# A change to a kernel

A Trainium2 kernel in raw Bass. Each change is traced through the code before it is run; then its result is given, and at the end why.

## The inputs

From the reference program:

~~~python
D_MODEL = 2048
BATCH = 1
SEQ = 256
DEPTH = 2
GRID_W = 64
D_MIX = D_MODEL
N_MIXERS = 4
D_GROUP = D_MIX // N_MIXERS
HEAD_DIM = 64
N_NA_HEADS = D_GROUP // HEAD_DIM
N_RET_HEADS = D_GROUP // HEAD_DIM
N_FFT_GROUPS = 4
FFT_GROUP_DIM = D_GROUP // N_FFT_GROUPS
NA_KH_MAX = 8
NA_KW = 16
RET_CHUNK = 128
CONV_WIDTH = 31
ROPE_BASE = 10000.0
EPS = 1e-6
N_IN_PIECES = 13
D_IN = N_IN_PIECES * D_GROUP
CTX_LEN = 256
N_MIXERS_2 = 2
N_POOL_LAYERS = (DEPTH + N_MIXERS_2 - 1) // N_MIXERS_2
N_MLA_LAYERS = DEPTH // N_MIXERS_2
POOL_WIDTH = D_MODEL
POOL_GROUPS = 4
POOL_GROUP_DIM = POOL_WIDTH // POOL_GROUPS
POOL_WINDOWS = (2, 4, 8, 16)
MLA_HEADS = 16
Q_LORA_RANK = 512
KV_LORA_RANK = 512
QK_NOPE_DIM = 128
QK_ROPE_DIM = 64
V_HEAD_DIM = 128
MLA_WIDTH = MLA_HEADS * V_HEAD_DIM
MLA_IN_WIDTH = Q_LORA_RANK + KV_LORA_RANK + QK_ROPE_DIM + MLA_WIDTH
MLA_SCALE = (QK_NOPE_DIM + QK_ROPE_DIM) ** -0.5
Q_BLOCK = 128
NORM_EPS = 1e-6
_drawn_inputs = setup_inputs
def setup_inputs(seed=0):
    out = dict(first_inputs(seed))
    for name, value in second_inputs(seed + 1).items():
        if name != "x":
            out[name + "_2"] = value
    return out
def setup_inputs(seed=0):
    import zlib
    import numpy as np
    out = dict(_drawn_inputs(seed))
    spreads = {}
    factors = {'norm_g': 8.0,
     'b_ada': 5.537,
     'na_rel_bias': 8.0,
     'conv_b': 8.0,
     'conv_ln_g': 8.0,
     'conv_ln_b': 8.0,
     'final_g': 29.602,
     'ada_b_2': 11.691,
     'pool_b_grp_2': 42.521,
     'mla_q_norm_2': 10.513,
     'post_norm_2': 3.232,
     'pool_scale_2': 4.172,
     'mla_kv_norm_2': 3.258}
    for name, (base, spread) in spreads.items():
        noise = np.random.default_rng([zlib.crc32(name.encode()), seed]).standard_normal(out[name].shape)
        drawn = base * np.exp(spread * noise) if base else spread * noise
        out[name] = __import__('jax').numpy.asarray(drawn.astype(out[name].dtype))
    for name, factor in factors.items():
        out[name] = (out[name] * factor).astype(out[name].dtype)
    return out
~~~

## The kernel

This version passes the check below. Parts that the changes do not touch are left out, as marked.

~~~python
from contextlib import ExitStack
import numpy as np
import concourse.bass as bass
from concourse import mybir
F32 = mybir.dt.float32
F32R = mybir.dt.float32r
ALU = mybir.AluOpType
ACT = mybir.ActivationFunctionType
AX_X = mybir.AxisListType.X
ds = bass.ds
P = 128
D = 2048
KT = D // P
SEQ = 256
TT = SEQ // P
DEPTH = 2
GRP = 512
NCH = GRP // P
# ... lines 19 to 28 left out
RING = 4
SLOT_K = 2
BLK = KT // SLOT_K
# ... lines 32 to 48 left out
ADA_AT = [4] * 8 + [3, 3, 3, 3, 2, 2] + [3, 3, 2, 2, 2, 2, 2] + [2, 2, 2, 2, 2, 3, 3] + [3, 3, 3, 3, 2, 2] + [0]
ADA_FIRST = [sum(ADA_AT[:t]) for t in range(len(ADA_AT))]
ADA_END = [t for t in range(1, STEPS) if ADA_FIRST[t] % ADA_SLOTS == 0 and ADA_FIRST[t] > ADA_FIRST[t - 1]]
X_OUT_AT = [ADA_FIRST[OUT_STEP + 3] + 2, ADA_FIRST[OUT_STEP + 5] + 2]
assert len(ADA_AT) == STEPS and sum(ADA_AT) == 6 * ADA_SLOTS and len(ADA_END) == 6
OUT_ORDER = [2, 3, 4, 5, 0, 1, 6, 7]
COLS = {}
NCOL = 0
for name_, n_ in [("c", 16), ("c2", 16), ("cctx", 16), ("norm_g", 32), ("pre", 32), ("b_ada", 192),
                  ("final_g", 16), ("post", 32), ("conv_b", 8), ("ln_g", 8), ("ln_b", 8), ("conv_w", 248),
                  ("b_grp", 16), ("p_scale", 16), ("q_norm", 4), ("kv_norm", 4), ("logit", 32)]:
    COLS[name_] = NCOL
    NCOL += n_
CUR = {}
CURW = 0
for name_, base_, per_, shift_, n_ in [("conv_w", "conv_w", 124, 0, 124), ("conv_b", "conv_b", 4, 0, 4),
                                       ("ln_g", "ln_g", 4, 0, 4), ("ln_b", "ln_b", 4, 0, 4),
                                       ("b_gate", "b_ada", 48, 32, 16), ("b_next", "b_ada", 48, 48, 32),
                                       ("norm_next", "norm_g", 16, 16, 16), ("lgam", None, 16, 0, 16),
                                       ("c_next", None, 16, 0, 16)]:
    CUR[name_] = (CURW, base_, per_, shift_, n_)
    CURW += n_
CTX = 256
ALL = SEQ + CTX
AT = ALL // P
POOL_WINDOWS = (2, 4, 8, 16)
MLA_HEADS = 16
PAIRS = MLA_HEADS // 2
NOPE, ROPE, VD = 128, 64, 128
LORA = 512
UQ_W = 2 * (NOPE + ROPE)
UKV_W = 2 * (NOPE + VD)
MLA_SCALE = float((NOPE + ROPE) ** -0.5)
POOL_STAGES = [s for g in range(4) for s in (("u", g, 8, 6), ("gate", g, 8, 8), ("grp", g, 2, 2))]
# ... lines 83 to 88 stand in the diff
MLA_OUT0 = PAIR0 + 4 * PAIRS
ADA_POOL0 = (4 + 6 * DEPTH) * ADA_SLOTS
ADA_MLA0 = ADA_POOL0 + 6 * ADA_SLOTS
def shape_tables():
    f = np.float32
    t = np.arange(SEQ)
    parts = {"ident": np.eye(P)}
    ang = 2 * np.pi * ((t[:, None] * t[None, :]) % SEQ) / SEQ
    norm = 1.0 / np.sqrt(SEQ * P)
    dft = np.concatenate([np.cos(ang), np.sin(ang)], 1) * norm
    parts["dft_t"] = dft.reshape(TT, P, 512).transpose(1, 0, 2).reshape(P, -1)
    c = np.arange(P)
    angc = 2 * np.pi * ((c[:, None] * c[None, :]) % P) / P
    parts["dft_c"] = np.concatenate([np.cos(angc), -np.sin(angc)], 1)
    half = HD // 2
    inv = (f(10000.0) ** (-np.arange(half, dtype=f) / f(half))).astype(f)
    a = (np.arange(SEQ, dtype=f)[None, :] * inv[:, None]).astype(f)
    parts["rot_cos"] = np.tile(np.cos(a), (4, 1))
    parts["rot_sin"] = np.tile(np.concatenate([-np.sin(a), np.sin(a)], 0), (2, 1))
    diff = t[None, :] - t[:, None]
    parts["lag_f"] = np.maximum(diff, 0).reshape(TT, P, SEQ).transpose(1, 0, 2).reshape(P, -1)
    parts["lag_b"] = np.maximum(-diff, 0).reshape(TT, P, SEQ).transpose(1, 0, 2).reshape(P, -1)
    w = np.arange(GRID_W)
    start = np.clip(w - NA_KW // 2, 0, GRID_W - NA_KW)
    rel = w[None, :] - start[:, None]
    parts["mask"] = np.tile(np.where((rel >= 0) & (rel < NA_KW), 0.0, MASKED), (2, 1))
    b = np.zeros((P, P))
    b[:64, :64] = b[64:, 64:] = 1.0 / HD
    parts["head_mean"] = b
    return pack(parts)
def pack(parts):
    at, off = {}, 0
    for k, v in parts.items():
        at[k] = (off, v.shape[1])
        off += v.shape[1]
    return at, np.ascontiguousarray(np.concatenate(list(parts.values()), 1).astype(np.float32))
# ... lines 125 to 150 left out
def program(nc, x, w_in, w_small, w_out, ada_w, cols_d, rel_d, tab_d, ctx_in, pool_in, pool_grp, pool_out, mla_in,
# ... lines 152 to 154 left out
    with ExitStack() as ctx:
# ... lines 156 to 159 left out
        w_raw = sb("w_raw", [P, RING, SLOT_K * 512])
        wh = sb("wh", [P, RING, SLOT_K * 512], F32R)
        wl = sb("wl", [P, RING, SLOT_K * 512], F32R)
# ... lines 163 to 193 left out
        bh = sb("bh", [P, KT, ALL], F32R)
        bl = sb("bl", [P, KT, ALL], F32R)
        phase_p = ExitStack()
        ub = sb("ub", [P, AT, 512], where=phase_p)
        ph = sb("ph", [P, NCH, ALL], F32R, where=phase_p)
        pl = sb("pl", [P, NCH, ALL], F32R, where=phase_p)
        ptab = sb("ptab", [P, 4 * TT * SEQ], where=phase_p)
# ... lines 201 to 238 left out
        ob = xb[:, :].rearrange("p (k t) -> p k t", k=KT)
# ... lines 240 to 253 left out
        dg2, rows2 = ptab[:, 0:1024], ptab[:, 1024:2048]
        dgm, rowm = (a[:, :, :].rearrange("p a n -> p (a n)") for a in (vb, ada_acc))
        turn_b = lambda n: vb[:, 1, 0:512] if n else ub[:, 2, :]
        st = small
        def uq_parts(r):
            raw = w_raw[:, r, 0:SLOT_K * UQ_W].rearrange("p (k h n) -> p k h n", k=SLOT_K, h=2)
            hl_ = [a[:, r, 0:SLOT_K * UQ_W].rearrange("p (k n) -> p k n", k=SLOT_K) for a in (wh, wl)]
# ... lines 261 to 263 left out
        ps = ctx.enter_context(nc.psum_tensor("ps", [P, 8, 512], F32))
        def bank(i, n=1):
            return ps[:, i:i + n, :].rearrange("p b n -> p (b n)")
        w_landed = [sem(f"w_landed{r}") for r in range(RING)]
        w_hi, w_lo, w_used = sem("w_hi"), sem("w_lo"), sem("w_used")
# ... lines 269 to 301 left out
        fin_x, stored = sem("fin_x"), sem("stored")
        b_in, b_ssq, b_var, b_std, b_rstd, b_xn, b_T, b_ht, b_hi, b_lo = (
            sem("b_" + n) for n in ("in", "ssq", "var", "std", "rstd", "xn", "T", "ht", "hi", "lo"))
        p_u, p_ps, p_hi, p_lo, p_gate, p_grp, p_ohi, p_olo, p_y, p_sc = (
            sem("p_" + n) for n in ("u", "ps", "hi", "lo", "gate", "grp", "ohi", "olo", "y", "sc"))
# ... lines 307 to 315 left out
        KR0 = MLA0 + 16
# ... lines 317 to 329 left out
        def layer_slots():
            for _, piece, _ in PIECES:
                for s in range(BLK):
                    yield "in", piece * GRP, s
            for m in range(2):
                for s in range(NCH // SLOT_K):
# ... lines 336 to 340 left out
        def _(sp):
# ... lines 342 to 347 left out
            with sp.Fori(0, DEPTH) as l:
                for g, (kind, at, s) in enumerate(layer_slots()):
                    if not (at == 0 and s == 0 and kind != "small"):
                        sp.wait_ge(w_lo, l * SLOTS_A + g + 1)
                    if kind == "in":
                        src = w_in_v[:, ds(l, 1), SLOT_K * s:SLOT_K * s + SLOT_K, at:at + GRP]
                    elif kind == "small":
                        src = small_v[:, ds(l, 1), NCH * at + SLOT_K * s:NCH * at + SLOT_K * s + SLOT_K, :]
                    else:
                        src = out_v[:, ds(l, 1), SLOT_K * s:SLOT_K * s + SLOT_K, at:at + GRP]
                    dst = w_raw[:, g % RING, :].rearrange("p (o k n) -> p o k n", k=SLOT_K, o=1)
# ... lines 359 to 364 left out
            def load(g, src, width=512, k=SLOT_K):
# ... lines 366 to 371 left out
            g = POOL0
            for kind, i, n, _ in POOL_STAGES:
                for s in range(n):
                    k = slice(SLOT_K * s, SLOT_K * s + SLOT_K)
                    at = i * GRP + (D if kind == "gate" else 0)
                    load(g, pgr[i, :, k, :] if kind == "grp" else (pout if kind == "out" else pin)[:, k, at:at + GRP])
                    g += 1
            for kind, i, n, _ in MLA_STAGES:
                for s in range(n):
                    k = slice(SLOT_K * s, SLOT_K * s + SLOT_K)
# ... lines 382 to 392 left out
            with sp.Fori(0, PAIRS) as p:
                for i in range(4):
# ... lines 395 to 398 left out
                    dst = w_raw[:, r, 0:SLOT_K * w].rearrange("p (k n) -> p k n", k=SLOT_K)
                    sp.dma_start(dst, src[:, 2 * s:2 * s + 2, ds(p * w, w)]).then_inc(w_landed[r], 16)
            g = MLA_OUT0
            for q in range(4):
                for s in range(BLK):
                    load(g, mout[:, SLOT_K * s:SLOT_K * s + SLOT_K, q * GRP:(q + 1) * GRP])
                    g += 1
        @block.gpsimd
        def _(pool):
            pool.memset(ones[:, :], 1.0).then_inc(set_up, 1)
            pool.memset(ada_acc[:, :, :], 0.0).then_inc(w_lo, RING)
            pool.memset(small[:, :], 0.0).then_inc(w_used, RING)
# ... lines 411 to 413 left out
            pool.wait_ge(w_used, RING)
# ... lines 415 to 458 left out
            pool.dma_start(ptab[:, :], pool_tab_d).then_inc(tabs_in, 16)
# ... lines 460 to 467 left out
            for q in range(4):
# ... lines 469 to 471 left out
                pool.dma_start(ub[:, 0:TT, :], save_v[:, :, a]).then_inc(t_x, 16)
                pool.dma_start(ub[:, TT:AT, :], ctx_v[:, :, a]).then_inc(t_x, 16)
# ... lines 474 to 478 left out
            pool.wait_ge(p_olo, 16)
# ... lines 480 to 487 left out
        def _(pe):
            def mm3(dst, ah, al, bh, bl, start, stop):
                pe.matmul(dst, ah, bh, start=start, stop=False, skip_group_check=True)
                pe.matmul(dst, al, bh, start=False, stop=False, skip_group_check=True)
                return pe.matmul(dst, ah, bl, start=False, stop=stop, skip_group_check=True)
            def slot(g, count, turned, bank0, k0, first, last, act_h, act_l):
                r = g % RING
                pe.wait_ge(w_lo, count + RING + 1)
                for kk in range(SLOT_K):
                    a, z = first and kk == 0, last and kk == SLOT_K - 1
# ... lines 498 to 509 left out
                mm.then_inc(w_used, 1)
# ... lines 511 to 524 left out
            with pe.Fori(0, DEPTH) as l:
# ... lines 526 to 537 left out
                def mixers(t):
                    h = t - NA0 - 2
                    if 0 <= h < HEADS:
# ... lines 541 to 544 left out
                        for kt in range(TT):
                            mm = pe.matmul(ps[lo:lo + 64, 6, 0:SEQ], nv_[:, kt, h * HD:(h + 1) * HD],
                                           ptr[:, h % 2, kt * SEQ:(kt + 1) * SEQ], start=kt == 0, stop=kt == TT - 1)
                        mm.then_inc(na_pv, 1)
                    h = t - NA0 - 1
                    if 0 <= h < HEADS:
# ... lines 551 to 553 left out
                        for kt in range(TT):
                            for i in range(TT):
                                mm = pe.transpose(ps[:, 5, kt * SEQ + i * P:kt * SEQ + (i + 1) * P],
                                                  sp_[:, h % 2, i * SEQ + kt * P:i * SEQ + (kt + 1) * P], ident)
# ... lines 558 to 578 left out
                    if 0 <= h < HEADS:
# ... lines 580 to 585 left out
                        for kt in range(TT):
                            mm = pe.matmul(ps[lo:lo + 64, 6, 0:SEQ], rv_[:, kt, h * HD:(h + 1) * HD],
                                           rp[:, h % 2, kt * SEQ:(kt + 1) * SEQ], start=kt == 0, stop=kt == TT - 1)
# ... lines 589 to 616 left out
                    if 0 <= g < NCH and (t - FFT0) % 2 == 0:
# ... lines 618 to 623 left out
                        for kt in range(TT):
                            mm = pe.matmul(ps[:, 7, :], fx[:, kt, g * P:(g + 1) * P], dft[:, kt, :],
                                           start=kt == 0, stop=kt == TT - 1)
# ... lines 627 to 646 left out
                for t in range(2 * NP_):
# ... lines 648 to 654 left out
                    for i in range(RING):
                        g = t * RING + i
                        s = g % BLK
                        if p == 0:
                            pe.wait_ge(h_lo, l * 8 + s + 1)
                        slot(g, l * SLOTS_A + g, turned, 2 * (p % 2), SLOT_K * s, s == 0, s == BLK - 1, hh, hl)
                mixers(SMALL_STEP)
                pe.wait_ge(piece_out, l * NP_ + 12)
                for i in range(RING):
# ... lines 664 to 670 left out
                        pe.wait_ge(rt_p, l * 8 + 8)
                    slot(g, l * SLOTS_A + g, True, 2 + 2 * m, SLOT_K * s, s == 0, s == 1,
                         chunks(sh if m else yh), chunks(sl if m else yl))
                for q in range(4):
                    pe.wait_ge(dg_ok, l * 4 + q + 1)
                    if q:
                        pe.wait_ge(row_ok, l * 4 + q)
                    pe.wait_ge(ada_read, l * 6 + ada_made[0])
                    pe.matmul(ps[:, 7, :], ones[:, :], diag, start=True, stop=True).then_inc(row_ps, 1)
                    if q == 0:
                        pe.wait_ge(piece_out, l * NP_ + 13)
                    elif q == 1:
                        pe.wait_ge(small_mul, l * 2 + 1)
                    else:
                        pe.wait_ge(res_ok, l * 4 + q - 1)
                    for i in range(BLK):
                        g = (OUT_STEP + 2 * q) * RING + i
                        s = OUT_ORDER[i]
                        if i == RING and OUT_STEP + 2 * q + 1 in ADA_END:
                            mixers(OUT_STEP + 2 * q + 1)
                        if q == 0:
                            pe.wait_ge(o_lo, l * 8 + i + 1)
                        slot(g, l * SLOTS_A + g, False, 2 * (q % 2), SLOT_K * s, i == 0, i == BLK - 1, hh, hl)
            for q in range(4):
                pe.wait_ge(dg_ok, 4 * DEPTH + q + 1)
                pe.wait_ge(row_ok, 4 * DEPTH + q)
                pe.matmul(ps[:, 7, :], ones[:, :], diag, start=True, stop=True).then_inc(row_ps, 1)
            def turn_x(n):
                pe.wait_ge(b_xn, n + 1)
                for k in range(KT):
                    if k >= 8:
                        pe.wait_ge(b_ht, n * KT + k - 7)
                    for t in range(AT):
# ... lines 704 to 709 stand in the diff
                for kk in range(SLOT_K):
                    a, z = first and kk == 0, last and kk == SLOT_K - 1
                    for j in range(chunks_):
                        w = slice(kk * 512 + j * P, kk * 512 + (j + 1) * P)
                        b, c = bank0 + j // per, (j % per) * n
                        mm = mm3(ps[:, b, c:c + n], wh[:, r, w], wl[:, r, w], ah[:, k0 + kk, 0:n], al[:, k0 + kk, 0:n],
                                 a and j % per == 0, z)
                mm.then_inc(w_used, 1)
            def slot_N(g, bank0, k0, first, last, ah, al, tiles_):
                r = g % RING
                pe.wait_ge(w_lo, g + RING + 1)
                for kk in range(SLOT_K):
                    w = slice(kk * 512, (kk + 1) * 512)
                    for t in range(tiles_):
                        tk = slice(t * P, (t + 1) * P)
                        mm = mm3(ps[:, bank0 + t, :], ah[:, k0 + kk, tk], al[:, k0 + kk, tk], wh[:, r, w], wl[:, r, w],
                                 first and kk == 0, last and kk == SLOT_K - 1)
                mm.then_inc(w_used, 1)
            turn_x(0)
            g = POOL0
            for kind, i, n, _ in POOL_STAGES:
                if kind == "u" and i == 0:
                    pe.wait_ge(b_ht, KT - 4)
                elif kind == "u":
                    ada_columns(15 + i, 0)
                    pe.wait_ge(ada_read, 16 + i)
                elif kind == "gate":
                    if i == 0:
                        pe.wait_ge(b_ht, KT)
# ... lines 739 to 753 stand in the diff
                    pe.wait_ge(ada_read, 20)
                elif i == 1:
                    pe.wait_ge(p_grp, 16)
                else:
                    pe.wait_ge(p_y, i - 1)
                    if i == 2:
                        ada_columns(20, 0)
                        pe.wait_ge(ada_read, 21)
                for s in range(n):
                    k0 = SLOT_K * s
                    if kind in ("u", "gate") and i == 0:
                        pe.wait_ge(b_lo, k0 + 2)
# ... lines 766 to 771 stand in the diff
                        slot_T(g, 4, k0, s == 0, s == n - 1, ph, pl, ALL)
                    else:
                        if i == 0:
                            pe.wait_ge(p_olo, s + 1)
                        slot_N(g, 4 * (i % 2), k0, s == 0, s == n - 1, bh, bl, AT)
                    g += 1
            pe.wait_ge(p_y, 3)
            ada_columns(21, 0)
            for q in range(4):
                pe.wait_ge(t_dg, q + 1)
                pe.wait_ge(p_y, 4)
                if q:
                    pe.wait_ge(t_row, q)
                for v in range(2):
                    mm = pe.matmul(ps[:, 4 + v, :], ones[:, :], dg2[:, v * 512:(v + 1) * 512], start=True, stop=True)
                mm.then_inc(t_ps, 1)
            turn_x(1)
            for kind, i, n, _ in MLA_STAGES:
                if kind == "ckv":
                    pe.wait_ge(b_ht, KT + KT - 4)
                elif kind == "cq":
                    pe.wait_ge(b_ht, KT + KT)
                elif kind == "kr":
                    ada_columns(22)
                    pe.wait_ge(ada_read, 23)
                    pe.wait_ge(m_sq, 1)
                    for c in range(NCH):
                        mm = pe.matmul(ps[:, 7, :], ones[:, :], sqb[:, c, :], start=c == 0, stop=c == NCH - 1)
                    mm.then_inc(m_ssq, 1)
                elif i == 0:
                    pe.wait_ge(m_sq, 2)
                    pe.wait_ge(m_var, 1)
                    for c in range(NCH):
                        mm = pe.matmul(ps[:, 7, 0:SEQ], ones[:, :], sqb[:, c, 0:SEQ], start=c == 0, stop=c == NCH - 1)
# ... lines 806 to 816 left out
                for s in range(n):
                    k0 = SLOT_K * s
                    if kind == "ckv":
                        pe.wait_ge(b_lo, KT + k0 + 2)
                        slot_T(g, 0, k0, s == 0, s == n - 1, bh, bl, ALL)
                    elif kind == "kr":
                        r = g % RING
                        pe.wait_ge(w_lo, g + RING + 1)
                        for kk in range(8):
                            w = slice(kk * P, (kk + 1) * P)
                            mm = mm3(ps[:, 6, :], wh[:, r, w], wl[:, r, w], bh[:, 8 * s + kk, :], bl[:, 8 * s + kk, :],
                                     s == 0 and kk == 0, s == 1 and kk == 7)
                        mm.then_inc(w_used, 1)
                    else:
                        b0 = 4 if kind == "cq" else (0, 2, 4, 0)[i]
                        slot_T(g, b0, k0, s == 0, s == n - 1, bh, bl, SEQ, per=2)
                    g += 1
            def proj_q(p, r0):
                for s in range(2):
                    r = (r0 + s) % RING
                    pe.wait_ge(w_lo, p * 4 + (PAIR0 + s + RING + 1))
                    for kk in range(SLOT_K):
# ... lines 839 to 845 left out
                    mm.then_inc(w_used, 1)
            def proj_kv(p, r0, s):
                r = (r0 + 2 + s) % RING
                pe.wait_ge(w_lo, p * 4 + (PAIR0 + 2 + s + RING + 1))
                wv = [a[:, r, :].rearrange("p (k h n) -> p k h n", k=SLOT_K, h=2) for a in (wh, wl)]
                for kk in range(SLOT_K):
# ... lines 852 to 860 left out
                mm.then_inc(w_used, 1)
# ... lines 862 to 872 left out
            def turn_p(n, h, bank0):
                pe.wait_ge(a_p, n + 1)
                for kt in range(AT):
                    for i in range(TT):
                        mm = pe.transpose(ps[:, bank0 + kt // 2, (kt % 2) * SEQ + i * P:(kt % 2) * SEQ + (i + 1) * P],
                                          pm[:, h, i * 512 + kt * P:i * 512 + (kt + 1) * P], idm)
                mm.then_inc(a_T, 1)
            def values(n, b, h, off):
                pe.wait_ge(a_pt, n + 1)
                for kt in range(AT):
                    mm = pe.matmul(ps[:, 0, off:off + SEQ], vb[:, b, kt * 256 + h * VD:kt * 256 + (h + 1) * VD],
                                   ptm[:, h, kt * SEQ:(kt + 1) * SEQ], start=kt == 0, stop=kt == AT - 1)
# ... lines 885 to 927 left out
            for q in range(4):
# ... lines 929 to 935 left out
                for s in range(BLK):
                    if q == 0:
                        pe.wait_ge(p_olo, 8 + s + 1)
                    slot_N(g, 4 + 2 * (q % 2), SLOT_K * s, s == 0, s == BLK - 1, bh, bl, TT)
                    g += 1
        @block.scalar
        def _(act):
# ... lines 943 to 954 left out
            def his(t, base, turn):
                for i in range(RING):
                    g = t * RING + i
                    act.wait_ge(w_landed[g % RING], turn * 16 + (t + 1) * 16)
                    act.wait_ge(w_used, base + g + 1)
                    act.activation(wh[:, g % RING, :], w_raw[:, g % RING, :], ACT.Copy).then_inc(w_hi, 1)
# ... lines 961 to 978 left out
            with act.Fori(0, DEPTH) as l:
                base = l * SLOTS_A
                rsqrt_std(var_ok, l + 1, small[:, 42:44], std_ok)
                for n in range(8):
                    act.wait_ge(ht_ok, l * 8 + n + 1)
                    act.activation(hh[:, 2 * n:2 * n + 2, :].rearrange("p k t -> p (k t)"), ht[:, n % 2, :],
                                   ACT.Copy).then_inc(h_hi, 1)
                def pieces_out(t):
# ... lines 987 to 989 left out
                    if name in ("na_q", "na_k", "na_v", "ret_v", "fft_x"):
# ... lines 991 to 994 left out
                        act.activation(dst, src, ACT.Copy, scale=sc).then_inc(piece_out, 1)
                    elif name in ("ret_q", "ret_k"):
# ... lines 997 to 1000 left out
                        act.activation(dst[:, :], src, ACT.Copy, scale=sc)
                        for b in range(4):
                            c = b ^ 1
                            ins = act.activation(rsw[32 * b:32 * b + 32, :], src[32 * c:32 * c + 32, :], ACT.Copy,
                                                 scale=sc)
                        ins.then_inc(piece_out, 1)
                    elif name == "cv_a":
                        act.activation(u[:, :, HALO:HALO + SEQ], src.rearrange("p (c t) -> p c t", c=NCH),
                                       ACT.Copy).then_inc(piece_out, 1)
# ... lines 1010 to 1021 left out
                def mixers(t):
                    h = t - NA0 - 2
                    if 0 <= h < HEADS and h % 2:
# ... lines 1025 to 1027 left out
                        act.activation(o[:, 4 + h // 2, :], ps[:, 6, 0:SEQ], ACT.Copy).then_inc(na_out, 1)
                    h = t - NA0 - 1
                    if 0 <= h < HEADS:
# ... lines 1031 to 1033 left out
                        act.activation(ptr[:, h % 2, :], ps[:, 5, :], ACT.Copy).then_inc(na_pt, 1)
# ... lines 1035 to 1054 left out
                    if 0 <= g < NCH and (t - FFT0) % 2 == 0:
                        act.wait_ge(ft_uv, l * NCH + g + 1)
                        act.activation(uv[:, g % 2, :], ps[:, 7, :], ACT.Copy).then_inc(ft_uv_sb, 1)
                    elif 0 <= g < NCH:
                        act.wait_ge(ft_y, l * NCH + g + 1)
                        act.activation(yh[:, g * SEQ:(g + 1) * SEQ], ps[:, 7, 0:SEQ], ACT.Copy).then_inc(ft_hi, 1)
# ... lines 1061 to 1063 left out
                    if t == LN0 + 1:
# ... lines 1065 to 1070 left out
                        act.activation(sh[:, :], yc.rearrange("p c t -> p (c t)"), ACT.Copy).then_inc(cv_hi, 1)
                for t in range(STEPS):
# ... lines 1073 to 1076 left out
                    if t in (SMALL_STEP, SMALL_STEP + 1):
                        for i in range(4):
                            n = (t - SMALL_STEP) * 4 + i
                            k = SLOT_K * OUT_ORDER[n]
# ... lines 1081 to 1084 left out
                            act.activation(hh[:, k:k + 2, :], o[:, k:k + 2, :], ACT.Copy).then_inc(o_hi, 1)
                    if t >= OUT_STEP and (t - OUT_STEP) % 2 == 0:
# ... lines 1087 to 1090 left out
                        act.activation(row, ps[:, 7, :], ACT.Copy).then_inc(row_ok, 1)
# ... lines 1092 to 1099 left out
                    act.wait_ge(b_ssq, n * 4 + q)
                for t in range(AT):
                    ins = act.activation(dst[:, t, :], x4[:, t, q * GRP:(q + 1) * GRP], ACT.Square,
                                         accum_out=small[:, 24 + 4 * t + q:25 + 4 * t + q])
                ins.then_inc(b_ssq, 1)
            rsqrt_std(var_ok, DEPTH + 1, small[:, 42:44], std_ok)
            for q in range(4):
                act.wait_ge(row_ps, 4 * DEPTH + q + 1)
                if q:
                    act.wait_ge(fin_x, q)
                act.activation(row, ps[:, 7, :], ACT.Copy).then_inc(row_ok, 1)
                if q == 1:
                    act.wait_ge(b_in, 16)
                if q:
                    squares_b(0, q - 1, ub)
            act.wait_ge(fin_x, 4)
            squares_b(0, 3, ub)
            def hi(g, n16=1):
                r = g % RING
                act.wait_ge(w_landed[r], 16 * (g // RING + n16))
                act.wait_ge(w_used, g + 1)
                act.activation(wh[:, r, :], w_raw[:, r, :], ACT.Copy).then_inc(w_hi, 1)
            def norm_tokens(n):
                rsqrt_std(b_var, n + 1, st[:, 12:16], b_std)
                for k in range(KT):
                    act.wait_ge(b_ht, n * KT + k + 1)
                    act.activation(bh[:, k, :], (ub[:, k % 2, :] if n == 0 else vb[:, 0, (k % 2) * 512:(k % 2 + 1) * 512]),
                                   ACT.Copy).then_inc(b_hi, 1)
            def y_out(n, src, dst, t0, q, tiles_):
                act.activation(dst, src, ACT.Copy).then_inc(y_copied, 1)
                act.wait_ge(y_copied, n + 1)
                for t in range(tiles_):
                    ins = act.activation(src[:, t, :], src[:, t, :], ACT.Square,
                                         accum_out=st[:, t0 + 4 * t + q:t0 + 4 * t + q + 1])
# ... lines 1134 to 1158 stand in the diff
                    y_out(q, bank4(4 * (q % 2), 4), x4[:, :, q * GRP:(q + 1) * GRP], 24, q, AT)
            g = POOL0
            for kind, i, n, _ in POOL_STAGES:
                for s in range(n):
                    hi(g)
# ... lines 1164 to 1169 stand in the diff
                act.wait_ge(t_ps, n + q + 1)
                if q:
                    act.wait_ge(t_mul, off + q * width)
                act.activation(row_, bank(4, 2) if width == 4 else ps[:, 0, :], ACT.Copy).then_inc(t_row, 1)
            rsqrt_std(p_sc, 1, st[:, 12:16], b_std)
            for q in range(4):
                tail(0, q, 4, rows2, 0)
                if q:
                    act.wait_ge(t_add, 4 * q)
                    squares_b(1, q - 1, pl)
            act.wait_ge(t_add, 16)
            squares_b(1, 3, pl)
            norm_tokens(1)
            def mla_extras(kind, i):
                if kind == "cq":
                    act.activation(ckvr, bank4(0, 4), ACT.Copy).then_inc(m_out, 1)
                    act.wait_ge(m_out, 1)
                    act.activation(sqb, ckvr, ACT.Square).then_inc(m_sq, 1)
                elif kind == "kr":
                    act.wait_ge(w_used, KR0 + RING)
                    act.activation(cqr, bank(4, 2).rearrange("p (c t) -> p c t", c=NCH), ACT.Copy).then_inc(m_out, 1)
                    rsqrt_std(m_var, 1, rs_t, m_std)
                    act.wait_ge(m_out, 2)
                    act.activation(sqb[:, :, 0:SEQ], cqr, ACT.Square).then_inc(m_sq, 1)
                    act.wait_ge(m_n, 1)
                    act.activation(kvh[:, :, :], ckvr, ACT.Copy).then_inc(m_hi, 1)
                elif kind == "g" and i == 0:
                    act.activation(krr, ps[:, 6, :], ACT.Copy).then_inc(m_out, 1)
                    rsqrt_std(m_var, 2, rs_t[:, 0:SEQ], m_std)
                    act.wait_ge(m_n, 2)
                    act.activation(cqh[:, :, :], cqr, ACT.Copy).then_inc(m_hi, 1)
                else:
                    j = i - 1
                    if j == 0:
# ... lines 1204 to 1212 left out
            act.wait_ge(w_used, PAIR0 + RING)
            mla_extras("g", 4)
            def his_pair(p, which):
                for i in which:
# ... lines 1217 to 1219 left out
                    act.wait_ge(w_used, p * 4 + (g + 1))
                    if i >= 2:
                        act.activation(wh[:, r, :], w_raw[:, r, :], ACT.Copy).then_inc(w_hi, 1)
                    else:
                        for raw, hi_, _ in uq_parts(r):
                            ins = act.activation(hi_, raw, ACT.Copy)
                        ins.then_inc(w_hi, 1)
            def q_out(p, b):
                act.wait_ge(w_used, p * 4 + (PAIR0 + 2 + RING))
                act.activation(qm[:, b, :], bank(0, 2)[:, 0:768], ACT.Copy).then_inc(a_q, 1)
            def kv_out(p, b):
                act.wait_ge(w_used, p * 4 + (PAIR0 + 4 + RING))
                act.activation(km[:, b, :], bank(4, 2), ACT.Copy)
                act.activation(vb[:, b, :], bank(6, 2), ACT.Copy).then_inc(a_k, 1)
# ... lines 1234 to 1239 left out
            def turned_out(n, h, bank0):
                act.wait_ge(a_T, n + 1)
                act.activation(ptm[:, h, :], bank(bank0, 2), ACT.Copy).then_inc(a_pt, 1)
# ... lines 1243 to 1261 left out
            def om_hi(first, last):
                for s in range(first, last):
                    act.wait_ge(a_o, 2 * s + 2)
                    act.activation(bh[:, 2 * s:2 * s + 2, 0:SEQ], om[:, 2 * s:2 * s + 2, :], ACT.Copy).then_inc(p_ohi, 1)
# ... lines 1266 to 1277 left out
            def mla_out_extras(q):
                if q == 0:
                    om_hi(PAIRS - 2, PAIRS)
                else:
                    if q == 1:
                        act.wait_ge(t_ps, 5)
                        act.activation(rowm, bank(0, 4), ACT.Copy).then_inc(t_row, 1)
                    y_out(4 + q - 1, bank4(4 + 2 * ((q - 1) % 2), 2), ym[:, :, (q - 1) * GRP:q * GRP], 40, q - 1, TT)
            for q in range(4):
                for s in range(BLK):
                    act.wait_ge(w_landed[g % RING], 16 * (g // RING + 1 + landed_twice(g)))
                    act.wait_ge(w_used, g + 1)
                    act.activation(wh[:, g % RING, :], w_raw[:, g % RING, :], ACT.Copy).then_inc(w_hi, 1)
# ... lines 1291 to 1293 left out
            act.wait_ge(w_used, g + RING)
# ... lines 1295 to 1297 left out
        def _(dve):
# ... lines 1299 to 1353 left out
            def residual(l, q):
                dve.wait_ge(w_used, l * SLOTS_A + (OUT_STEP + 2 * q + 2) * RING + RING)
# ... lines 1356 to 1366 left out
            def lo(t, i, base):
                g = t * RING + i
                dve.wait_ge(w_hi, base + g + 1)
                dve.tensor_tensor(wl[:, g % RING, :], w_raw[:, g % RING, :], wh[:, g % RING, :].bitcast(F32),
                                  ALU.subtract).then_inc(w_lo, 1)
# ... lines 1372 to 1383 left out
            with dve.Fori(0, DEPTH) as l:
# ... lines 1385 to 1399 left out
                for n in range(9):
# ... lines 1401 to 1410 left out
                    if n:
# ... lines 1412 to 1414 left out
                        dve.tensor_tensor(b, ht[:, (n - 1) % 2, :], a.bitcast(F32), ALU.subtract).then_inc(h_lo, 1)
# ... lines 1416 to 1446 left out
                def convolve(first, last):
                    for i in range(first, last):
# ... lines 1449 to 1511 left out
                def mixers_last(t):
# ... lines 1513 to 1534 left out
                    if 0 <= g < NCH and (t - FFT0) % 2:
                        dve.wait_ge(ft_hi, l * NCH + g + 1)
                        a = slice(g * SEQ, (g + 1) * SEQ)
                        dve.tensor_tensor(yl[:, a], ps[:, 7, 0:SEQ], yh[:, a].bitcast(F32),
                                          ALU.subtract).then_inc(ft_lo, 1)
                    if t == LN0 + 1:
# ... lines 1541 to 1544 left out
                        dve.tensor_tensor(sl[:, :], yc.rearrange("p c t -> p (c t)"), sh[:, :].bitcast(F32),
                                          ALU.subtract).then_inc(cv_lo, 1)
# ... lines 1547 to 1567 left out
                for t in range(STEPS):
# ... lines 1569 to 1590 left out
                    if t in (SMALL_STEP, OUT_STEP):
                        for i in range(4):
                            n = (t - SMALL_STEP) * 4 + i
                            k = SLOT_K * OUT_ORDER[n]
                            dve.wait_ge(o_hi, l * 8 + n + 1)
                            dve.tensor_tensor(hl[:, k:k + 2, :], o[:, k:k + 2, :], hh[:, k:k + 2, :].bitcast(F32),
                                              ALU.subtract).then_inc(o_lo, 1)
# ... lines 1598 to 1619 left out
            def lo_of(g, width=SLOT_K * 512):
                r = g % RING
                dve.wait_ge(w_hi, g + 1)
                dve.tensor_tensor(wl[:, r, 0:width], w_raw[:, r, 0:width], wh[:, r, 0:width].bitcast(F32),
                                  ALU.subtract).then_inc(w_lo, 1)
            def h_of(n):
                dve.wait_ge(b_ssq, n * 4 + 4)
                link(dve.tensor_reduce(st[:, 8:12], st[:, 24:40].rearrange("p (t q) -> p t q", q=4), AX_X, ALU.add))
                dve.tensor_scalar(st[:, 12:16], st[:, 8:12], 1.0 / D, EPS, ALU.mult, ALU.add).then_inc(b_var, 1)
                dve.wait_ge(b_std, 1 if n == 0 else 3)
                dve.reciprocal(st[:, 16:20], st[:, 12:16]).then_inc(b_rstd, 1)
                dve.wait_ge(b_rstd, n + 1)
                for t in range(AT):
                    ins = dve.tensor_scalar(turn_b(n)[:, t * P:(t + 1) * P], idm, st[:, 16 + t:17 + t], None, ALU.mult)
                ins.then_inc(b_xn, 1)
                dve.wait_ge(mod_ok, 6 if n == 0 else 8)
                buf = lambda k: ub[:, k % 2, :] if n == 0 else vb[:, 0, (k % 2) * 512:(k % 2 + 1) * 512]
                for k in range(KT + 1):
                    if k < KT:
                        if k >= 2:
                            dve.wait_ge(b_lo, n * KT + k - 1)
                        dve.wait_ge(b_T, n * KT + k + 1)
                        for v in range(2):
                            a = slice(v * SEQ, (v + 1) * SEQ)
                            ins = dve.tensor_scalar(buf(k)[:, a], ps[:, k % 8, a], mod[:, v, 16 + k:17 + k],
                                                    mod[:, v, k:k + 1], ALU.mult, ALU.add)
                        ins.then_inc(b_ht, 1)
                    if k:
                        dve.wait_ge(b_hi, n * KT + k)
                        dve.tensor_tensor(bl[:, k - 1, :], buf(k - 1), bh[:, k - 1, :].bitcast(F32),
                                          ALU.subtract).then_inc(b_lo, 1)
            def ada_more(n, vecs):
                if n % ADA_SLOTS:
                    dve.wait_ge(ada_used, n + ADA_RING)
                r, turn = (n - ADA_EARLY) % ADA_RING, (n - ADA_EARLY) // ADA_RING
                ada_slot(ada_raw[:, r, :], ada_landed[r], 16 * (turn + 1), n % ADA_SLOTS, vecs, csil[:, 1, :])
            dve.wait_ge(tabs_in, 32)
            h_of(0)
            def grp_out(i):
                for c in range(NCH):
                    k = 4 * i + c
                    dve.tensor_scalar(ob[:, k, :], ob[:, k, :], cl("p_scale", k), None, ALU.mult).then_inc(p_sc2, 1)
# ... lines 1662 to 1667 stand in the diff
                    if j < 2:
                        ada_result(16 + j, 2, j, cl("b_ada", 2 * 48 + 32 + 8 * j, 8), None, 0)
# ... lines 1670 to 1676 stand in the diff
                                          ALU.subtract).then_inc(p_lo, 1)
# ... lines 1678 to 1687 stand in the diff
            def stages(list_, g, a, vecs, extras):
                for kind, i, n, m in list_:
                    mid = min(3, n - 1)
                    left = m
                    for s in range(n):
                        lo_of(g)
# ... lines 1694 to 1699 stand in the diff
                                ada_more(a, vecs)
                                a += 1
                            left -= k
                return g, a
            g, a = stages(POOL_STAGES, g, a, 2, pool_extras)
            ada_result(21, 1, 1, cl("b_ada", 3 * 48 + 24, 8), cl("pre", 24, 8), 0)
            def gate_norm(n):
                m = mod[:, 0:2, 32:48]
                dve.wait_ge(ada_read, 22 if n == 0 else 24)
                dve.tensor_tensor(m, m, bc(cl("post", 16 * n, 16), 2), ALU.mult).then_inc(t_gp, 1)
                dve.wait_ge(t_gp, n + 1)
            def y_norm(n, tiles_, t0):
                dve.wait_ge(p_y, 4 * n + 4)
                link(dve.tensor_reduce(st[:, 12:12 + tiles_],
                                       st[:, t0:t0 + 4 * tiles_].rearrange("p (t q) -> p t q", q=4), AX_X, ALU.add))
                dve.tensor_scalar(st[:, 12:12 + tiles_], st[:, 12:12 + tiles_], 1.0 / D, EPS, ALU.mult,
                                  ALU.add).then_inc(p_sc, 1)
            def tail(n, q, v_count, dg, ident_, row_, y, add, width, off):
                if q:
                    dve.wait_ge(t_ps, 4 * n + q)
                for v in range(v_count):
                    for j in range(4):
                        ins = dve.tensor_scalar(dg[:, v * 512 + j * P:v * 512 + (j + 1) * P], ident_,
                                                mod[:, v, 32 + 4 * q + j:33 + 4 * q + j], None, ALU.mult)
                ins.then_inc(t_dg, 1)
                if q == 0:
                    dve.wait_ge(b_std, 2 if n == 0 else 4)
                    link(dve.reciprocal(st[:, 16:16 + width], st[:, 12:12 + width]))
                dve.wait_ge(t_row, 4 * n + q + 1)
                c = slice(q * GRP, (q + 1) * GRP)
                for t in range(width):
                    r_ = row_[:, (t // TT) * 512:(t // TT) * 512 + 512]
                    dve.scalar_tensor_tensor(y[:, t, c], y[:, t, c], st[:, 16 + t:17 + t], r_, ALU.mult,
                                             ALU.mult).then_inc(t_mul, 1)
# ... lines 1734 to 1743 left out
            for q in range(4):
                tail(0, q, 2, dg2, idm, rows2, x4, lambda t, c: (x4[:, t, c], ub[:, t, :]), AT, 0)
            h_of(1)
            def mla_extras(kind, i):
                if kind == "kr":
# ... lines 1749 to 1758 left out
                    dve.tensor_tensor(kvl[:, :, :], ckvr, kvh[:, :, :].bitcast(F32), ALU.subtract).then_inc(m_lo, 1)
                elif kind == "g" and i == 0:
# ... lines 1761 to 1770 left out
                    dve.tensor_tensor(cql[:, :, :], cqr, cqh[:, :, :].bitcast(F32), ALU.subtract).then_inc(m_lo, 1)
# ... lines 1772 to 1780 left out
            def los_pair(p, which):
                for i in which:
# ... lines 1783 to 1785 left out
                    if i >= 2:
                        dve.tensor_tensor(wl[:, r, :], w_raw[:, r, :], wh[:, r, :].bitcast(F32),
                                          ALU.subtract).then_inc(w_lo, 1)
                    else:
                        for raw, hi_, lo_ in uq_parts(r):
                            ins = dve.tensor_tensor(lo_, raw, hi_.bitcast(F32), ALU.subtract)
# ... lines 1792 to 1836 left out
            def om_lo(first, last):
                for s in range(first, last):
                    dve.wait_ge(p_ohi, 8 + s + 1)
                    dve.tensor_tensor(bl[:, 2 * s:2 * s + 2, 0:SEQ], om[:, 2 * s:2 * s + 2, :],
                                      bh[:, 2 * s:2 * s + 2, 0:SEQ].bitcast(F32), ALU.subtract).then_inc(p_olo, 1)
# ... lines 1842 to 1855 left out
            for q in range(4):
                for s in range(BLK):
# ... lines 1858 to 1924 left out
~~~

## The check

Each version is built for the chip and then run in the instruction-level simulator with its race detector on. The run must end, and the outputs must be finite and agree with the reference within bounds. A version can fail by a data race, a semaphore race, a deadlock, NaN or inf, wrong values, a read of memory that it has not written, or a refusal by the build. The simulator fills memory that was never written with NaN and refuses most reads of bytes that still belong to an earlier tile.

## Change 1, to the kernel above

~~~diff
--- before.py
+++ after.py
@@ -83,6 +83,8 @@
 POOL_STAGES += [("out", q, 8, 8) for q in range(4)]
 MLA_STAGES = [("ckv", 0, 8, 8), ("cq", 0, 8, 8), ("kr", 0, 2, 2), ("g", 0, 8, 8), ("g", 1, 8, 6), ("g", 2, 8, 0),
               ("g", 3, 8, 0)]
+GROUP_SLOTS = 2 * BLK + NCH // SLOT_K
+POOL_AT = 5
 POOL0 = DEPTH * SLOTS_A
 MLA0 = POOL0 + sum(s[2] for s in POOL_STAGES)
 PAIR0 = MLA0 + sum(s[2] for s in MLA_STAGES)
@@ -704,6 +706,16 @@
                         mm = pe.matmul(ps[:, k % 8, t * P:(t + 1) * P], x4[:, t, k * P:(k + 1) * P],
                                        turn_b(n)[:, t * P:(t + 1) * P], start=True, stop=True)
                     mm.then_inc(b_T, 1)
+            def pool_tokens(i):
+                pe.wait_ge(p_u, i + 1)
+                m = ptab[:, i * TT * SEQ:(i + 1) * TT * SEQ].rearrange("p (k t) -> p k t", k=TT)
+                for c in range(NCH):
+                    for seq in range(2):
+                        for kt in range(TT):
+                            mm = pe.matmul(ps[:, c, seq * SEQ:(seq + 1) * SEQ],
+                                           ub[:, seq * TT + kt, c * P:(c + 1) * P], m[:, kt, :],
+                                           start=kt == 0, stop=kt == TT - 1)
+                    mm.then_inc(p_ps, 1)
             def slot_T(g, bank0, k0, first, last, ah, al, n, chunks_=NCH, per=1):
                 r = g % RING
                 pe.wait_ge(w_lo, g + RING + 1)
@@ -739,15 +751,6 @@
                     else:
                         pe.wait_ge(p_grp, 4 * i)
                 elif kind == "grp":
-                    pe.wait_ge(p_u, i + 1)
-                    m = ptab[:, i * TT * SEQ:(i + 1) * TT * SEQ].rearrange("p (k t) -> p k t", k=TT)
-                    for c in range(NCH):
-                        for seq in range(2):
-                            for kt in range(TT):
-                                mm = pe.matmul(ps[:, c, seq * SEQ:(seq + 1) * SEQ],
-                                               ub[:, seq * TT + kt, c * P:(c + 1) * P], m[:, kt, :],
-                                               start=kt == 0, stop=kt == TT - 1)
-                        mm.then_inc(p_ps, 1)
                     pe.wait_ge(p_gate, i + 1)
                 elif i == 0:
                     ada_columns(19, 0)
@@ -766,6 +769,8 @@
                     if kind == "u":
                         slot_N(g, 0, k0, s == 0, s == n - 1, bh, bl, AT)
                     elif kind == "gate":
+                        if s == POOL_AT:
+                            pool_tokens(i)
                         slot_T(g, 4, k0, s == 0, s == n - 1, bh, bl, ALL)
                     elif kind == "grp":
                         pe.wait_ge(p_lo, 4 * i + k0 + 2)
@@ -1134,25 +1139,28 @@
                 ins.then_inc(p_y, 1)
             bank4 = lambda i, n: bank(i, n).rearrange("p (t n) -> p t n", t=n)
             norm_tokens(0)
+            def ob_hi(first, last):
+                act.wait_ge(p_grp, 2 * last)
+                for s in range(first, last):
+                    act.activation(bh[:, 2 * s:2 * s + 2, :], ob[:, 2 * s:2 * s + 2, :], ACT.Copy).then_inc(p_ohi, 1)
             def pool_extras(kind, i):
                 if kind == "gate":
                     if i:
                         act.wait_ge(p_ps, 4 * i)
                     act.activation(ub[:, :, :], bank4(0, 4), ACT.Copy).then_inc(p_u, 1)
-                elif kind == "grp":
+                elif kind == "pooled":
                     for c in range(NCH):
                         act.wait_ge(p_ps, 4 * i + c + 1)
                         act.activation(ph[:, c, :], ps[:, c, :], ACT.Copy).then_inc(p_hi, 1)
+                elif kind == "grp":
                     if i == 0:
                         act.wait_ge(stored, 32 + 64 * DEPTH)
+                    act.wait_ge(w_used, POOL0 + GROUP_SLOTS * i + 2 * BLK + RING)
                     act.activation(ob[:, 4 * i:4 * i + 4, :], bank4(4, 4), ACT.Silu).then_inc(p_gate, 1)
+                    if i == 3:
+                        ob_hi(0, 6)
                 elif kind == "out" and i == 0:
-                    for s in range(8):
-                        if s == 6:
-                            act.wait_ge(p_grp, 16)
-                        elif s == 0:
-                            act.wait_ge(p_grp, 12)
-                        act.activation(bh[:, 2 * s:2 * s + 2, :], ob[:, 2 * s:2 * s + 2, :], ACT.Copy).then_inc(p_ohi, 1)
+                    ob_hi(6, 8)
                 elif kind == "out":
                     q = i - 1
                     act.wait_ge(p_olo, 8)
@@ -1164,6 +1172,8 @@
                     g += 1
                     if s == min(3, n - 1):
                         pool_extras(kind, i)
+                    if kind == "gate" and s == n - 1:
+                        pool_extras("pooled", i)
             act.wait_ge(w_used, MLA0 + RING)
             pool_extras("out", 4)
             def tail(n, q, width, row_, off):
@@ -1662,6 +1672,11 @@
                     dve.wait_ge(p_sc2, k + 1)
                     dve.scalar_tensor_tensor(ob[:, k, :], ps[:, 4 + c, :], cl("b_grp", k), ob[:, k, :], ALU.add,
                                              ALU.mult).then_inc(p_grp, 1)
+            def ob_lo(first, last):
+                for s in range(first, last):
+                    dve.wait_ge(p_ohi, s + 1)
+                    dve.tensor_tensor(bl[:, 2 * s:2 * s + 2, :], ob[:, 2 * s:2 * s + 2, :],
+                                      bh[:, 2 * s:2 * s + 2, :].bitcast(F32), ALU.subtract).then_inc(p_olo, 1)
             def pool_extras(kind, i):
                 if kind == "u" and i:
                     j = i - 1
@@ -1670,7 +1685,9 @@
                     else:
                         ada_result(16 + j, 0, j - 2, cl("b_ada", 3 * 48 + 8 * (j - 2), 8), None, 0)
                     grp_out(i - 1)
-                elif kind == "grp":
+                elif kind == "grp" and i == 3:
+                    ob_lo(0, 6)
+                elif kind == "pooled":
                     for c in range(NCH):
                         dve.wait_ge(p_hi, 4 * i + c + 1)
                         dve.tensor_tensor(pl[:, c, :], ps[:, c, :], ph[:, c, :].bitcast(F32),
@@ -1678,10 +1695,7 @@
                 elif kind == "out" and i == 0:
                     ada_result(19, 0, 1, cl("b_ada", 3 * 48 + 8, 8), None, 0)
                     grp_out(3)
-                    for s in range(8):
-                        dve.wait_ge(p_ohi, s + 1)
-                        dve.tensor_tensor(bl[:, 2 * s:2 * s + 2, :], ob[:, 2 * s:2 * s + 2, :],
-                                          bh[:, 2 * s:2 * s + 2, :].bitcast(F32), ALU.subtract).then_inc(p_olo, 1)
+                    ob_lo(6, 8)
                 elif kind == "out" and i == 2:
                     ada_result(20, 1, 0, cl("b_ada", 3 * 48 + 16, 8), cl("pre", 16, 8), 0)
             g, a = POOL0, ADA_POOL0
@@ -1694,6 +1708,8 @@
                         g += 1
                         if s == mid:
                             extras(kind, i)
+                        if kind == "gate" and s == n - 1:
+                            extras("pooled", i)
                         if s >= mid:
                             k = -(-left // (n - s))
                             for _ in range(k):
~~~

### Trace

1. The diff, hunk by hunk.
- Constants: `GROUP_SLOTS = 2 * BLK + NCH // SLOT_K` = 16 + 2 = 18, and `POOL_AT = 5`.
- PE: the `ub` × `ptab` matmuls into banks 0-3 become `pool_tokens(i)`, with `p_u` waited and `p_ps` incremented.
- PE: that block leaves the "grp" stage; `p_gate` is still waited there.
- PE: the call is made in "gate" before slot 5.
- ACT: `ob_hi` is new. The `ph` copies (`p_hi`) move to a "pooled" hook. "grp" gains a `w_used` wait and, at i == 3, `ob_hi(0, 6)`. "out" 0 keeps `ob_hi(6, 8)`.
- ACT loop: "pooled" is called after gate slot 7.
- DVE: `ob_lo` is new, the `pl` subtraction moves to "pooled", "grp" 3 runs `ob_lo(0, 6)`, and "out" 0 runs `ob_lo(6, 8)`.
- DVE `stages`: "pooled" is called after gate slot 7.

2. Slot arithmetic. Each group has u 8, gate 8 and grp 2 slots, so 18. Gate i covers POOL0+18i+8 to POOL0+18i+15. `w_used` starts at RING = 4, so it reads slot+5 after a slot completes. `hi(g)` waits for g+1, meaning slot g-4 is complete.

3. Can PE at gate slot 5 wait for ever on `p_u`? ACT produces it after `hi` of gate slot 3, which waits for u slot 7. That slot precedes the gate on PE. For i ≥ 1 ACT first waits `p_ps` ≥ 4*i, supplied by `pool_tokens(i-1)` one group earlier. PE slots 0 to 4 need only `lo_of`, and DVE reaches them without touching "pooled". No cycle here.

4. Does `pool_tokens` overwrite live PSUM? It writes banks 0-3. The u result there is read by `act.activation(ub[:, :, :], bank4(0, 4), ...)`, which gives `p_u`; PE waits `p_u` i+1. Gate accumulates at `slot_T(g, 4, ...)`, one 512-wide bank per chunk, banks 4-7. The Trainium skill's PSUM page says a starting matmul clears written bits only over its own bank, so a pool matmul between gate slots 4 and 5 leaves the gate sums alone. Inside one pool bank, the second `seq` group starts after the first has finished, so clearing its bits loses no data.

5. Inputs of the moved matmuls. `ub` is covered by `p_u`. For `ptab` at i = 0: DVE waits `tabs_in` 32 before `h_of(0)`, and PE's gate 0 waits `b_ht` 16, produced after it. At i = 0 the ACT write of `ub` follows the u slots, which waited `b_lo` up to 16, so the norm buffers in `ub` are finished with. Later rewrites of `ub` wait `p_ps` 4, 8, 12.

6. "pooled" on ACT and DVE. ACT has issued hi through gate slot 7 and DVE has issued `lo_of` through gate slot 7, so PE can finish the gate. ACT waits `p_ps` 4i+1..4i+4; DVE waits `p_hi` 4i+1..4i+4. Could both read one bank together? DVE takes bank c only after ACT's read of c completes; ACT is then on c+1. PE is on banks 4-7 or on a later pool bank.

7. Reuse of `ph` and `pl`: group i-1's grp slots read them. PE runs `pool_tokens(i)` after those slots, and the `p_ps` increment comes from a later PE matmul. The TensorE page says matmuls start and complete in program order. ACT's write therefore follows the reads, and DVE follows through `p_hi`.

8. Next writer of banks 0-3: u of group i+1, with `ada_columns` before it. Grp slots wait `p_lo` 4i+2 at k0 = 0 and 4i+4 at k0 = 2. Both the ACT and DVE reads have then ended. For i = 3 the same covers `ada_columns(19, 0)` and `slot_N` of out 0.

9. What did the removed order supply to the Silu? Formerly the `p_ps` waits just before it implied that all gate slots were done. Now `p_ps` says only that slots 0 to 4 are done, and `hi` of grp slot 1 gives gate slot 5. The final sums need slots 6 and 7. The added wait is POOL0+18i+16+4; gate slot 7 is POOL0+18i+15, whose completion makes `w_used` = POOL0+18i+20. Exact for i = 0 (+20) and i = 3 (+74). PE cannot go further, since it stands at `p_gate` i+1, and nothing it still owes before that value depends on this Silu.

10. DVE readers of that Silu. `grp_out(i)` runs at slot 3 of the next u (of out 0 for i = 3), after `lo_of`, whose `w_hi` came from an ACT copy that waited for grp's last slot; PE ran that slot after `p_gate`. This orders both `ob` and banks 4-7. The next gate waits `p_grp` 4*i before writing banks 4-7; out 1 waits 16.

11. Early `ob_hi(0, 6)`. It writes `bh` chunks 0-11, the operand of gate 3. Is any reader left? ACT has just waited for gate slot 7 of group 3, and grp reads `ph`/`pl`. Data: `p_grp` ≥ 12 means `grp_out` 0, 1, 2 wrote `ob` chunks 0-11, exactly s = 0..5. `grp_out(2)` runs at u 3, before this point on DVE, so the wait is met without DVE passing grp 3.

12. `ob_lo(0, 6)` on DVE follows `lo_of` of both grp slots, so PE's grp slots are fed before DVE waits `p_ohi` 1..6. ACT reaches `ob_hi` after the Silu, which waits only for PE's gate. `bl` chunks 0-11 have no reader left, by the `w_used` → `p_ohi` chain. This closes on those two waits.

13. Out 0. PE waits `ada_read` 20, made by DVE at out slot 3; `hi` there needs grp slot 1, already run. Then `grp_out(3)` brings `p_grp` to 16, ACT runs `ob_hi(6, 8)` for chunks 12-15, and DVE runs `ob_lo(6, 8)`. `p_ohi` and `p_olo` end at 8, in the same increment order. PE slot s waits `p_olo` s+1, with slots 6 and 7 held for the late chunks. Slots 4 and up also need `w_lo` issued after these extras, and neither `ob_hi` nor `ob_lo` needs those slots. ACT's out 1 still waits `p_olo` 8 before overwriting `x4`.

14. ada pacing: DVE still runs the same `ada_more` counts at the same slots. In gate, those after slot 7 now follow "pooled". "pooled" depends on `pool_tokens`, before which PE asks for `ada_read` at u; that request is already met. The hidden body of `ada_slot` and the Pool queue's waits around its `ub` loads are not printed. Every visible count they could use (`p_ps`, `p_olo`) ends unchanged, and even `p_olo` ≥ 1 now follows `p_ps` 16 through pooled 3.

15. Names and legality. "pooled" matches no other branch and MLA has no "gate" kind. `ob_hi` and `ob_lo` are defined before use. The operands are the old ones on the same engines, and no allocation changes.

16. Weighing: no fault follows from the printed lines. The riskiest access is the Silu read of banks 4-7, together with the early overwrite of `bh`. Both close on `act.wait_ge(w_used, POOL0 + GROUP_SLOTS * i + 2 * BLK + RING)`, which counts exactly to the last gate slot. The remaining doubt lies in the left-out Pool waits. The forecast is that the version passes.

Verdict before the run: it passes the check (chance of passing: 91 in 100).

### Result

The version passed the check.

## Why change 1 passed

A near version failed with a data race:

~~~text
PsumBankConflict: PSUM bank conflict (core 0): Activation READ(ps) and the earlier PE WRITE(ps) both use PSUM bank 4, partitions 0-31, and nothing orders them: the earlier instruction is PE instruction #6387 and engine Activation is only synchronized with PE instructions through #6372.
Prior Instruction I-6636 :  PE Matmult out=[dt.float32@ps_set+2048:[[4096, 128], [1, 512]]] in=[dt.float32r@bl_set+6656:[[8192, 128], [1, 512]], dt.float32r@wh_set+2560:[[4096, 128], [1, 128]]] start_tensor_calc=False stop_tensor_calc=False tile_size=(128, 128) tile_position=(0, 0) 
[cut]
~~~

From that version to this one:

~~~diff
--- before.py
+++ after.py
@@ -84,8 +84,8 @@
 MLA_STAGES = [("ckv", 0, 8, 8), ("cq", 0, 8, 8), ("kr", 0, 2, 2), ("g", 0, 8, 8), ("g", 1, 8, 6), ("g", 2, 8, 0),
               ("g", 3, 8, 0)]
+GROUP_SLOTS = 2 * BLK + NCH // SLOT_K
 POOL_AT = 5
 POOL0 = DEPTH * SLOTS_A
 MLA0 = POOL0 + sum(s[2] for s in POOL_STAGES)
-OUT_POOL0 = MLA0 - 4 * BLK
 PAIR0 = MLA0 + sum(s[2] for s in MLA_STAGES)
 MLA_OUT0 = PAIR0 + 4 * PAIRS
@@ -1156,7 +1156,7 @@
                     if i == 0:
                         act.wait_ge(stored, 32 + 64 * DEPTH)
+                    act.wait_ge(w_used, POOL0 + GROUP_SLOTS * i + 2 * BLK + RING)
                     act.activation(ob[:, 4 * i:4 * i + 4, :], bank4(4, 4), ACT.Silu).then_inc(p_gate, 1)
                     if i == 3:
-                        act.wait_ge(w_used, OUT_POOL0 - 2 + RING)
                         ob_hi(0, 6)
                 elif kind == "out" and i == 0:
~~~

The change moves the `ub` × `ptab` matmuls to between gate slots 4 and 5. That removes the old protection of the Silu read. There, ACT first waited for `p_ps` up to 4i+4, incremented by PE matmuls issued after gate slot 7, so all of banks 4-7 was final. Now `p_ps` proves only gate slots 0 to 4. `hi` of grp slot 1 waits for `w_used` ≥ POOL0+18i+18, which proves slot 5. Slots 6 and 7 are covered by `act.wait_ge(w_used, POOL0 + GROUP_SLOTS * i + 2 * BLK + RING)`, that is POOL0+18i+20.

The near version lacks that line. The PE write in its message uses `bl_set+6656`, chunk 13, so gate slot 6 with kk = 1, into `ps_set+2048`, bank 4. It is that slot's 15th matmul, and 6387 − 15 = 6372: ACT was synchronized exactly through slot 5. Its `OUT_POOL0 - 2 + RING` wait has the right value, POOL0+74, but stands after the Silu and only for i == 3. It could protect `bh`, not the PSUM read.

The rule comes from the message, and the Trainium skill's PSUM page agrees: two engines on one bank and quadrant must be ordered.

On a chip. No chip run of this version is shown, and a pass in the simulator leaves that open.

The trace in hindsight. The forecast was right. Step 9 decided it: `p_ps` gives slots 0 to 4, `hi` of grp slot 1 gives slot 5, and the new wait gives slot 7, with +20 at i = 0 and +74 at i = 3. The near run's #6372 confirms the slot 5 boundary.

Step 3 is false in "PE slots 0 to 4 need only `lo_of`". Gate 0 also waits for `b_ht` KT and `b_lo` up to 10 in those slots, and later gates wait for `p_grp` 4*i. `grp_out(i-1)` supplies the latter at u slot 3, so there is still no cycle.

Step 14 rested on the unprinted `ada_slot` and Pool lines; the pass settles that doubt for the simulator.

To carry over. When a block of matmuls is moved earlier among accumulation slots, recount which slots its semaphore still proves complete, for every later reader of the accumulating PSUM banks. Check too that any replacement wait stands before that read in every iteration.
